# A change to a kernel

A Trainium2 kernel in raw Bass. Each change is traced through the code before it is run; then its result is given, and at the end why.

## The inputs

From the reference program:

~~~python
D_MODEL = 1024
BATCH = 1
SEQ = 256
DEPTH = 1
EPS = 1e-6
GRID_W = 64
D_MIX = D_MODEL
GLA_HEADS = 4
GLA_DK = 64
GLA_DV = 128
GLA_KEY_WIDTH = GLA_HEADS * GLA_DK
GLA_WIDTH = GLA_HEADS * GLA_DV
GLA_GATE_RANK = 16
GLA_GATE_NORM = 16.0
GLA_CHUNK = 64
ATT_HEADS = 8
ATT_KV_HEADS = 2
ATT_HEAD_DIM = 64
ATT_WIDTH = ATT_HEADS * ATT_HEAD_DIM
ATT_KV_WIDTH = ATT_KV_HEADS * ATT_HEAD_DIM
Q_BLOCK = 128
ROPE_THETA = 10000.0
N_GROUPS = 8
EXPERTS_PER_GROUP = 8
N_EXPERTS = N_GROUPS * EXPERTS_PER_GROUP
TOP_K = 2
D_EXPERT = 512
MOE_BLOCK = 128
IN_SIZES = (GLA_KEY_WIDTH, GLA_KEY_WIDTH, GLA_WIDTH, GLA_WIDTH,
            GLA_GATE_RANK, GLA_GATE_RANK,
            ATT_WIDTH, ATT_KV_WIDTH, ATT_KV_WIDTH)
D_IN = 2336
N_MEM = 256
NORM_EPS = 1e-6
NEG_INF = -1e30
MIX_WIDTH = D_MODEL
MOBA_WIDTH = MIX_WIDTH // 2
RET_WIDTH = MIX_WIDTH - MOBA_WIDTH
MOBA_HEAD_DIM = 64
MOBA_HEADS = MOBA_WIDTH // MOBA_HEAD_DIM
MOBA_BLOCK = 256
MOBA_TOPK = 3
MOBA_Q_BLOCK = 32
def setup_inputs(seed=0):
    out = dict(first_inputs(seed))
    for name, value in second_inputs(seed + 1).items():
        if name != "x":
            out[name + "_2"] = value
    return out
def setup_inputs(seed=0):
    import zlib
    import numpy as np
    out = dict(_drawn_inputs(seed))
    spreads = {}
    factors = {'gla_up_fwd_bias': 2.936,
     'gla_out_gain': 3.78,
     'q_norm_gain': 2.859,
     'k_norm_gain': 2.768,
     'b_group': 4.863,
     'b_expert': 5.897,
     'att_out_gain': 4.025,
     'norm2_gain': 2.816}
    for name, (base, spread) in spreads.items():
        noise = np.random.default_rng([zlib.crc32(name.encode()), seed]).standard_normal(out[name].shape)
        drawn = base * np.exp(spread * noise) if base else spread * noise
        out[name] = __import__('jax').numpy.asarray(drawn.astype(out[name].dtype))
    for name, factor in factors.items():
        out[name] = (out[name] * factor).astype(out[name].dtype)
    return out
~~~

## The kernel

This version passes the check below. Parts that the changes do not touch are left out, as marked.

~~~python
from contextlib import ExitStack
import numpy as np
import concourse.bass as bass
from concourse import mybir
F32 = mybir.dt.float32
I32 = mybir.dt.int32
ALU = mybir.AluOpType
ACT = mybir.ActivationFunctionType
AX = mybir.AxisListType
P = 128
SEQ, D = 256, 1024
TT = SEQ // P
# ... lines 13 to 15 left out
GATE_NORM = 16.0
GQA_H, GQA_KV, HD = 8, 2, 64
NG, EPG, NE, F_EXP = 8, 8, 64, 512
# ... lines 19 to 38 left out
RING, SLOT = 6, 4096
TOK = 32
BATCH = 4
# ... lines 42 to 47 left out
PRE_UNITS = 8
FAR = 4096.0
GQA_PAIRS = [(0, 2), (1, 3), (4, 6), (5, 7)]
MOE_UNITS = [(part, q) for q in range(BATCH) for part in ("gate", "up", "down")]
assert len(MOE_UNITS) == 2 * RING
def shape_constants():
# ... lines 54 to 57 left out
    half = GLA_CHUNK // 2
# ... lines 59 to 62 left out
    cols = {
# ... lines 64 to 68 left out
        "slot": np.tile(np.arange(TOK), (P, 1)),
# ... lines 70 to 84 left out
    at, n = {}, 0
    for name, a in cols.items():
        at[name] = (n, n + a.shape[1])
# ... lines 88 to 111 left out
def build(nc, t_in, consts, out):
    c1_at, c2_at = consts["c1_at"], consts["c2_at"]
    with ExitStack() as ctx:
# ... lines 115 to 121 stand in the diff
                ("n", "mix mix2 pc pf"),
                ("tp", "n1 mm mix n2 pm mix2 pc pf"),
                ("Ta", "n1 mm mix n2 pm mix2 pc cmix pf"),
                ("Tv", "n1 mm mix n2 pm mix2 pc cmix pf")):
# ... lines 126 to 141 left out
        for signal in ("sc", "nm", "exp", "scaled", "ptp", "PT", "pv"):
            for stage, base in (("gqa", 0), ("moba", 8), ("cross", 14)):
                counted[f"{stage}_{signal}"] = ("attention_" + signal, base, 1)
        for signal, name in (("gs_mm", "sc"), ("gs_tp", "ptp"), ("gs_act", "exp"), ("gs_dve", "PT")):
            counted[signal] = ("attention_" + name, 22, 1)
        for signal, base in (("gu_mm", 0), ("down_mm", 2 * GU_FIRST), ("down_fin", 2 * GU_FIRST + 4)):
            counted[signal] = ("ffn_mm", base, 1)
# ... lines 149 to 154 stand in the diff
        SUM_AT["co"] = SUM_AT["cq"] + 5
        counted["in2_T"], counted["down_T"] = ("down_T", 0, 1), ("down_T", SUM_AT["co"] + 5, 1)
# ... lines 157 to 180 left out
        def S(name):
            name = counted.get(name, (name,))[0]
            if name not in sems:
                sems[name] = ctx.enter_context(nc.semaphore(name))
            return sems[name]
        def at(name, value):
            _, base, stride = counted.get(name, (name, 0, 1))
            return S(name), base + stride * value
        ring = sb("ring", RING * SLOT)
        x = sb("x", TT * D).rearrange("p (t d) -> p t d", t=TT)
        xn = sb("xn", TT * D).rearrange("p (t d) -> p t d", t=TT)
        xT_ = sb("xT", KD * SEQ)
        xT = xT_.rearrange("p (k s) -> p k s", k=KD)
        mix_ = sb("mix", TT * D)
        mix = mix_.rearrange("p (t d) -> p t d", t=TT)
# ... lines 196 to 201 left out
        col_gain = sb("col_gain", 7 * KD).rearrange("p (r k) -> p r k", r=7)
# ... lines 203 to 206 left out
        def C1(name, lo=0, hi=None):
            a, b = c1_at[name]
            return c1[:, a + lo:(b if hi is None else a + hi)]
        def C2(name, lo=0, hi=None):
            a, b = c2_at[name]
            return c2[:, a + lo:(b if hi is None else a + hi)]
        ident = C1("ident")
        bank = [ctx.enter_context(nc.psum_tensor(f"bank{i}", [P, 512], F32)) for i in range(8)]
# ... lines 215 to 217 left out
        def slot(g):
            return ring[:, (g % RING) * SLOT:(g % RING + 1) * SLOT]
# ... lines 220 to 263 left out
        r8 = [temp(16).rearrange("p (t e) -> p t e", t=TT) for _ in range(6)]
        rg = [temp(16).rearrange("p (t e) -> p t e", t=TT) for _ in range(4)]
        rs = [temp(TT) for _ in range(12)]
# ... lines 267 to 395 left out
        def post_slot(u):
            return slot(POST_SLOTS[u % POST_RING])
        def post_wait(eng, u):
            eng.wait_ge(*at(f"w2_in{u % POST_RING}", 32 * (u // POST_RING + 1)))
# ... lines 400 to 413 stand in the diff
                sp.wait_ge(*at(*slot_read[g - RING]))
                u = OUT_G.index(g)
                sp.dma_start(slot(g).rearrange("p (k c) -> p k c", k=KD), chunks(t_in["w_out"][0])[:, :, 512 * u:512 * (u + 1)]
                             ).then_inc(S(f"w1_in{g % RING}"), 16)
            def moe_load(u, expert):
# ... lines 419 to 424 stand in the diff
                sp.dma_start(dst[:, :, 0:h], w[:, :, 0:h]).then_inc(S(f"moe_in{RING - 1}"), 16)
                sp.dma_start(dst[:, :, h:], w[:, :, h:]).then_inc(S("moe_half"), 16)
            def moe_slot_free(u, done):
                part, q = MOE_UNITS[u - RING]
                n = done + q + 1 if u >= RING else done - BATCH + q + 1
                sp.wait_ge(*at({"gate": "moe_g", "up": "moe_gu", "down": "moe_d"}[part], n))
            def experts_of(b, u):
                return bass.ds(b * BATCH + MOE_UNITS[u][1], 1)
            rows = chunks(t_in["w_ckv_2"][0])
# ... lines 434 to 439 stand in the diff
                else:
                    sp.wait_ge(*at(*slot_read[PRE_UNITS + u - RING]))
                moe_load(u, bass.ds(MOE_UNITS[u][1], 1))
                if u == 1:
                    sp.wait_ge(*at("mm_tp", TT))
                    resident(row_gain[:, 0, :], 6, 1, 0, "ckw_in")
                    sp.wait_ge(*at("rest_mm", 2))
                    sp.wait_ge(*at("gqa_qk", 1))
                    resident(c1[:, dead:dead + D], 7, 1, 0, "ckw_in")
                if PRE_UNITS + u - RING == SCRATCH:
                    sp.wait_ge(*at("mix_n", TT))
                    resident(aux[:, 0:4 * D], 0, 4, D, "cvw_in")
# ... lines 452 to 461 stand in the diff
                for u in range(RING, 2 * RING):
                    moe_slot_free(u, b * BATCH)
                    moe_load(u, experts_of(b, u))
                for u in range(RING):
# ... lines 466 to 473 left out
            sp.wait_ge(*at("rounds_ready", 1))
# ... lines 475 to 483 left out
            for u, (src, view, signal, value) in enumerate(post):
                if u < POST_RING:
                    part, q = MOE_UNITS[RING + (POST_SLOTS[u] - G2) % RING]
                    sp.wait_ge(S("moe_d" if part == "down" else "moe_gu"), rounds * NE + (q + 2 - BATCH))
                else:
                    sp.wait_ge(*at(post[u - POST_RING][2], post[u - POST_RING][3]))
                dst = view(post_slot(u))
                if isinstance(src, tuple):
                    for w in range(2):
                        sp.dma_start(dst[:, :, w, :], src[w]).then_inc(S(f"w2_in{u % POST_RING}"), 16)
                else:
                    h = src.shape[1] // 2
                    sp.dma_start(dst[:, 0:h, :], src[:, 0:h, :]).then_inc(S(f"w2_in{u % POST_RING}"), 16)
                    sp.dma_start(dst[:, h:, :], src[:, h:, :]).then_inc(S(f"w2_in{u % POST_RING}"), 16)
            for n, (t, lo, hi) in enumerate(((0, 0, D), (1, 0, 512), (1, 512, D))):
                sp.wait_ge(*at("ffn_x", n + 1))
                sp.dma_start(out_rows[:, t, lo:hi], x[:, t, lo:hi]).then_inc(S("stored"), 16)
            sp.wait_ge(*at("stored", 16 * 3))
        @block.gpsimd
        def _(pool):
            def load(dst, src, name):
                pool.dma_start(dst, src).then_inc(S(name), 16)
# ... lines 506 to 529 left out
                rstd_tile("n1", t, 0)
# ... lines 531 to 554 left out
                rstd_tile("n2", t, 4)
            pool.wait_ge(*at("gate_sum", 1))
            pool.tensor_tensor(r8[4], r8[1], rs[5].unsqueeze(2).to_broadcast([P, TT, EPG]), ALU.mult).then_inc(S("pool_chain"), 1)
            pool_chain[0] += 1
            pool.wait_ge(*at("pool_chain", pool_chain[0]))
            pool.tensor_tensor(gate_of.rearrange("p t (g e) -> p t g e", g=NG), rg[2].unsqueeze(3).to_broadcast([P, TT, NG, EPG]),
                               r8[4].unsqueeze(2).to_broadcast([P, TT, NG, EPG]), ALU.mult).then_inc(S("gates"), 1)
# ... lines 562 to 567 left out
                rstd_tile("pm", t, 38)
# ... lines 569 to 594 left out
        def _(pe):
            def transposes(name, src, t, b0=None):
# ... lines 597 to 599 left out
                for k in range(KD):
                    i = pe.transpose(bank[b0 + k // 4][:, (k % 4) * P:(k % 4 + 1) * P],
                                     src[:, t, k * P:(k + 1) * P], ident)
                i.then_inc(S(f"{name}_tp"), 1)
# ... lines 604 to 609 stand in the diff
            def product(name, lhsT, u, t, w, n=512, third=None, rows=None):
                for k in range(KD):
# ... lines 612 to 624 left out
            def linear_T(name, g, rhsT, j0=0, tiles=slice(0, SEQ), middle=None, free=None):
                w = post_slot(g).rearrange("p (k c) -> p k c", k=KD)
                lo, hi = tiles.start, tiles.stop
# ... lines 628 to 639 left out
            def cross_attention(lag):
# ... lines 641 to 673 left out
                for n in range(units + lag + 1):
                    if n < units:
                        scores(n)
                    if lag <= n < units + lag:
# ... lines 678 to 698 stand in the diff
                            if k == KD - 1:
                                i.then_inc(S("in_mm"), 1)
                            yield
            in_steps = in_products()
            def project(n):
# ... lines 704 to 710 stand in the diff
                if t == 0:
# ... lines 712 to 718 stand in the diff
                i = pe.transpose(bank[6][0:32, t * P:(t + 1) * P], proj[:, t, C_Z:C_Z + 32], ident)
            i.then_inc(S("zT_tp"), 1)
            pe.wait_ge(*at("colgain_in", 112))
            pe.transpose(bank[7][:, 0:7 * KD + 4], gain_rows, ident[0:7 * KD + 4, 0:7 * KD + 4]).then_inc(S("colgain_tp"), 1)
            project(6)
# ... lines 724 to 829 left out
            def out_part(u, t, part, gla_first=False):
                w = slot(OUT_G[u]).rearrange("p (k c) -> p k c", k=KD)
                pe.wait_ge(*at(f"w1_in{OUT_G[u] % RING}", 32))
                if part == "att":
                    pe.wait_ge(*at("att_o", t + 1))
                else:
                    wait_T("mix", t)
                for k in (range(4, KD) if part == "att" else range(4)):
                    a = att_oT[t][:, k - 4, :] if part == "att" else xT[:, k, t * P:(t + 1) * P]
                    i = pe.matmul(bank[product_bank("out", u, t)][:, :], a, w[:, k, :], start=(k == (0 if gla_first else 4)),
# ... lines 840 to 845 stand in the diff
                    if r == 0:
                        pe.wait_ge(*at("rest_exp", odd + 1))
# ... lines 848 to 936 left out
            def route(t, ks):
                if t == 0:
                    wait_T("n2", 0)
# ... lines 940 to 949 left out
            second_rows(0)
            out_part(1, 1, "att", True)
# ... lines 952 to 957 stand in the diff
                    i = pe.matmul(bank[2 + half][:, (k % 4) * P:(k % 4 + 1) * P], xn[:, t, k * P:(k + 1) * P], sel[:, t, :],
                                  start=(t == 0 and k % 4 == 0), stop=(t == TT - 1), skip_group_check=True)
                return i
            pe.wait_ge(*at("picked", 1))
# ... lines 962 to 968 stand in the diff
                first_gather(0, half)
# ... lines 970 to 976 stand in the diff
                first_gather(1, half).then_inc(S("moe_xg_mm"), 1)
# ... lines 978 to 986 left out
            with pe.Fori(0, rounds) as c, pe.Fori(0, NB) as b:
                it = c * NB + b
                def arrive(part, q):
                    u = MOE_UNITS.index((part, q))
                    pe.wait_ge(*at(f"moe_in{u % RING}", it * 32 + 16 * (u // RING + 1)))
# ... lines 992 to 1002 left out
                def memory_rows(q):
                    t, keys = q % 2, q // 2
                    weights, n, c = (ck_weights, CK_COLS, P + t * CK_COLS) if keys else (cv_weights, CV_COLS, t * CV_COLS)
                    if q == 0:
                        pe.wait_ge(*at("cvw_in", 48))
# ... lines 1008 to 1010 left out
                    for k in range(KD):
                        i = pe.matmul(bank[4][:, c:c + n], memT[:, k, t * P:(t + 1) * P],
# ... lines 1013 to 1018 stand in the diff
                        pe.wait_ge(*at("moe_y_a", it * (2 * BATCH) + 2 * q - 2))
                        pe.wait_ge(*at("moe_y_v", it * (2 * BATCH) + 2 * q - 2))
                    for k in range(4):
                        for m in range(4):
                            i = pe.matmul(bank[6 + q % 2][TOK * m:TOK * (m + 1), 0:SEQ],
# ... lines 1024 to 1026 left out
                def down_half(half):
                    q, w = BATCH - 1, slot(PRE_UNITS + 2 * RING - 1).rearrange("p (k c) -> p k c", k=4)
                    if half == 0:
                        arrive("down", q)
                        pe.wait_ge(*at("moe_hT", it * BATCH + q + 1))
# ... lines 1032 to 1042 stand in the diff
                def combine(t, half):
                    pe.wait_ge(*at("moe_y_a", it * (2 * BATCH) + 2 * BATCH - 1 + half))
                    pe.wait_ge(*at("moe_y_v", it * (2 * BATCH) + 2 * BATCH - 1 + half))
# ... lines 1046 to 1049 left out
                for q in range(BATCH):
# ... lines 1051 to 1068 left out
                    if q == 2:
                        memory_rows(3)
# ... lines 1071 to 1078 stand in the diff
            def unit_of(g):
                return post_slot(g).rearrange("p (k c) -> p k c", k=KD)
# ... lines 1081 to 1098 left out
            def in2_seven(u):
                (b11, b12, b21, b22), (t1, t2, t4) = in2_parts(u)
                s1, s2, s3, s4 = in2_S
                x00, x01, _, x11 = [gs_x[t][j] for t in range(TT) for j in range(2)]
# ... lines 1103 to 1300 left out
            def cq_products():
                (b11, b12, b21, b22), (t1, t2, t4) = in2_parts("cq")
                s1, s2, s3, s4 = in2_S
                x00, x01, _, x11 = [gs_x[t][j] for t in range(TT) for j in range(2)]
# ... lines 1305 to 1333 left out
            def co_products():
                (b11, b12, b21, b22), (t1, t2, t4) = in2_parts("co")
                s1, s2, s3, s4 = co_S
                x00, x01, _, x11 = [gs_x[t][j] for t in range(TT) for j in range(2)]
# ... lines 1338 to 1370 left out
            def gate_up_turn(i):
                _, quads, e11 = gate_up_buffers(i)
# ... lines 1373 to 1453 left out
        def _(act):
            A = nc.scalar.activation
            act_chain = [0]
            def link(i):
                i.then_inc(S("act_chain"), 1)
                act_chain[0] += 1
                act.wait_ge(*at("act_chain", act_chain[0]))
# ... lines 1461 to 1464 left out
            def square(name, src, col, junk, t):
                A(junk[:, t, :], src[:, t, :], ACT.Square, accum_out=stat[:, col + t:col + t + 1]
                  ).then_inc(S(f"{name}_ss"), 1)
            def evac_T(name, gain=None, dst=xT, tiles=range(TT), b0=(4, 6)):
                for t in tiles:
# ... lines 1470 to 1473 left out
                    else:
                        for k in range(4):
                            i = A(dst[:, k, t * P:(t + 1) * P], src[:, k * P:(k + 1) * P], ACT.Copy,
                                  scale=col_gain[:, gain, k:k + 1])
# ... lines 1478 to 1483 left out
            for r, name in enumerate(("g_pre_mix_2", "g_mem_2", "g_pre_cross_2", "g_pre_ffn_2",
                                      "norm2_gain", "final_gain")):
                act.dma_start(gain_rows[KD * (r + 1):KD * (r + 2), :], (t_in[name] if name == "final_gain" else t_in[name][0]).rearrange("(k p) -> k p", p=P)
                              ).then_inc(S("colgain_in"), 16)
            act.dma_start(gain_rows[7 * KD:7 * KD + 4, :], t_in["att_out_gain"][0].rearrange("(k p) -> k p", p=P)
                          ).then_inc(S("colgain_in"), 16)
            act.wait_ge(*at("colgain", 1))
# ... lines 1491 to 1498 stand in the diff
            act.wait_ge(*at("n1_rstd", 1))
            def in_evac(u):
                c, n = IN_UNITS[u]
                act.wait_ge(*at("in_mm", 2 * u + 1))
                A(proj[:, 0, c:c + n], bank[0][:, 0:n], ACT.Copy, scale=stat[:, 0:1]).then_inc(S("in_ev0"), 1)
# ... lines 1504 to 1522 left out
            for di in range(2):
                for ch in range(2):
# ... lines 1525 to 1530 left out
                    A(key_exp[:, i4, :, :].rearrange("p i t c -> p (i t) c")[:, :, o:o + GLA_CHUNK], b[:, :, 0, :], ACT.Exp,
                      scale=-1.0 / GATE_NORM).then_inc(S("sum_exp"), 1)
            for di in range(2):
                act.wait_ge(*at("rest_mm", di + 1))
                A(key_rest[:, di, :, :].rearrange("p t c -> p (t c)"), bank[6 + di][:, :], ACT.Exp,
                  scale=1.0 / GATE_NORM).then_inc(S("rest_exp"), 1)
# ... lines 1537 to 1540 left out
            for r in range(2):
                A(gqa_qT[:, 2 * r:2 * r + 2, :].rearrange("p r s -> p (r s)"), bank[2 + r][:, :], ACT.Copy,
                  scale=HD ** -0.5).then_inc(S("gqa_T"), 1)
# ... lines 1544 to 1552 left out
            def gla_copies(t):
                act.wait_ge(*at("gla_o", t + 1))
                for odd in range(2):
                    src = bank[6 + odd][:, 0:2 * P].rearrange("p (r d) -> p r d", r=2)
                    for dst, f, name in ((o_gla[:, t, :], ACT.Copy, "gla_oc"), (gate_tmp[:, 1, t, :], ACT.Square, "gla_sq")):
                        A(dst.rearrange("p (r o d) -> p r o d", r=2, o=2)[:, :, odd, :], src, f).then_inc(S(name), 1)
# ... lines 1559 to 1583 left out
            def second_evac(half):
                act.wait_ge(*at("n2_tp", 2 + half))
                for k in range(4):
                    i = A(xT[:, 4 * half + k, P:2 * P], bank[6 + half][:, k * P:(k + 1) * P], ACT.Copy,
                          scale=col_gain[:, 5, 4 * half + k:4 * half + k + 1])
                i.then_inc(S("n2_Ta"), 1)
            for t in range(TT):
# ... lines 1591 to 1597 stand in the diff
                    second_evac(1)
                act.wait_ge(*at("n2_rstd", t + 1))
                A(xn[:, t, :].rearrange("p (k q) -> p q k", k=KD), x[:, t, :].rearrange("p (q k) -> p q k", k=KD), ACT.Copy,
                  scale=stat[:, 4 + t:5 + t]).then_inc(S("n2_n"), 1)
            act.wait_ge(*at("route_d", 1))
            A(rg[1], rg[0], ACT.Exp).then_inc(S("route_e"), 1)
            act.wait_ge(*at("route_d", 2))
            A(r8[4], r8[2], ACT.Exp).then_inc(S("route_e"), 1)
# ... lines 1606 to 1617 left out
            with act.Fori(0, rounds) as c, act.Fori(0, NB) as b:
                it = c * NB + b
                def last_rows(half):
                    act.wait_ge(*at("moe_d" if half else "moe_d0", (it * BATCH + BATCH) if half else it + 1))
# ... lines 1622 to 1628 stand in the diff
                for q in range(BATCH):
                    rows_at = bass.ds(b * CV_COLS, CV_COLS)
                    homes = [(moe_v[:, :, rows_at], kept_v), (moe_k[:, :, rows_at], kept_k)]
                    homes = [(home, kept.rearrange("p (t c) -> p t c", t=TT)) for home, kept in homes]
                    if q == 2:
                        act.wait_ge(*at("cvw_in", 48))
# ... lines 1635 to 1650 left out
                    for m in (0, 2):
                        A(y_batch[TOK * q:TOK * (q + 1), SEQ * m:SEQ * (m + 1)],
                          bank[6 + q % 2][TOK * m:TOK * (m + 1), 0:SEQ], ACT.Copy).then_inc(S("moe_y_a"), 1)
            for t in range(TT):
                act.wait_ge(*at("pm_tp", 2 * t + 1))
                for k in range(4):
                    i = A(xT[:, k, t * P:(t + 1) * P], bank[4 + 2 * t][:, k * P:(k + 1) * P], ACT.Copy,
                          scale=col_gain[:, 1, k:k + 1])
# ... lines 1659 to 1662 left out
            def evac_even(name, n, dst_of, bank_of, scale=1.0):
                for u in range(n):
                    act.wait_ge(*at(f"{name}_mm", 2 * u + 1))
                    A(dst_of(u), bank_of(u), ACT.Copy, scale=scale).then_inc(S(f"{name}_ev0"), 1)
            def two_chunks(dst, j):
                return dst[:, 2 * j:2 * j + 2, :].rearrange("p k s -> p (k s)")
            squares("pm", x, 38, mix, lambda t: act.wait_ge(*at("x_final", t + 1)))
            def in2_first(u):
# ... lines 1671 to 1674 left out
                A(proj2[:, 1, c:c + SEQ], in2_bank[u][0][:, 0:SEQ], ACT.Copy, scale=r[1]).then_inc(S("in2_ev0"), 1)
            def in2_second(u):
                c, r = IN2_UNITS[u], [in2_scale[:, t:t + 1] for t in range(TT)]
                act.wait_ge(*at("in2_mm", IN2_MM[u] + 3))
                A(proj2[:, 0, c:c + SEQ], in2_bank[u][0][:, 0:SEQ], ACT.Copy, scale=r[0]).then_inc(S("in2_ev0"), 1)
            def in2_evac(u):
# ... lines 1681 to 1683 left out
                A(proj2[:, 0, IN2_UNITS[u]:IN2_UNITS[u] + 512], bank[0][:, :], ACT.Copy, scale=in2_scale[:, 0:1]).then_inc(S("in2_ev0"), 1)
# ... lines 1685 to 1703 left out
            for r in range(2):
                act.wait_ge(*at("m_tp", r + 1))
                A(two_chunks(m_qT, r), bank[2 + r][:, :], ACT.Copy, scale=HD ** -0.5).then_inc(S("m_T"), 1)
# ... lines 1707 to 1778 left out
            A(two_chunks(c_qT, 0), bank[0][:, :], ACT.Copy, scale=CROSS_D ** -0.5).then_inc(S("cq_ev0"), 1)
# ... lines 1780 to 1827 left out
            for n, c in enumerate(LAST_PARTS):
                act.wait_ge(*at("down_ev1", n + 1))
                A(xn[:, 1, c], y[:, 1, c], ACT.Square, scale=D ** -0.5, accum_out=stat[:, 114 + n:115 + n]).then_inc(S("last_ss"), 1)
        @block.vector
        def _(dve):
            V = nc.vector
            dve_chain = [0]
            V.memset(xn[:, 0, 0:P], 0.0).then_inc(S("clock_in"), 1)
            def link(i):
                i.then_inc(S("dve_chain"), 1)
                dve_chain[0] += 1
                dve.wait_ge(*at("dve_chain", dve_chain[0]))
# ... lines 1840 to 1848 left out
            def evac_T(name, gain=None, dst=xT, tiles=range(TT), b0=(4, 6)):
                for t in tiles:
# ... lines 1851 to 1854 left out
                    else:
                        i = V.tensor_tensor(dst[:, 4:8, t * P:(t + 1) * P], src[:, :].rearrange("p (k s) -> p k s", k=4),
                                            col_gain[:, gain, 4:8].unsqueeze(2).to_broadcast([P, 4, P]), ALU.mult)
                    i.then_inc(S(f"{name}_Tv"), 1)
# ... lines 1859 to 1869 stand in the diff
                dve.wait_ge(*at("in_mm", 2 * u + 2))
                V.tensor_scalar(proj[:, 1, c:c + n], bank[1][:, 0:n], stat[:, 1:2], None, ALU.mult
# ... lines 1872 to 1876 left out
            dve.wait_ge(*at("colgain_tp", 2))
            V.tensor_copy(att_col, bank[7][:, 7 * KD:7 * KD + 4])
            link(V.tensor_copy(col_gain[:, 1:, :].rearrange("p r k -> p (r k)"), bank[7][:, KD:7 * KD]))
            V.tensor_tensor(col_gain[:, 1, :], col_gain[:, 1, :], col_gain[:, 6, :], ALU.mult).then_inc(S("colgain"), 1)
# ... lines 1881 to 1893 left out
            for t in range(TT):
                dve.wait_ge(*at("gate_ln", t + 1))
                V.scalar_tensor_tensor(la[:, t, :], bank[6 + t][:, :], 0.0, gate_tmp[:, 0, t, :], ALU.min,
                                       ALU.subtract).then_inc(S("la"), 1)
# ... lines 1898 to 1944 left out
            def gqa_max(n):
                t, h = n // 4, GQA_PAIRS[n % 4][0]
                dve.wait_ge(*at("gqa_sc", n + 1))
                V.tensor_reduce(negmax[:, 8 * t + h:8 * t + h + 3:2], bank[2 + n % 2][:, :].rearrange("p (j s) -> p j s", j=2),
                                AX.X, ALU.max, negate=True).then_inc(S("gqa_nm"), 1)
# ... lines 1950 to 2060 left out
            evac_T("n2", 5, tiles=(0,))
# ... lines 2062 to 2068 left out
            V.tensor_scalar(slots_now, C1("slot"), -float(TOK), None, ALU.add).then_inc(S("moe_round"), 1)
            add_out("out", 1, 1)
            lg, le = logits[:, :, 0:NG], logits[:, :, NG:]
            def over(v, n):
                return v.unsqueeze(2).to_broadcast([P, TT, n])
            def pick(t, between=None):
# ... lines 2075 to 2095 left out
                V.scalar_tensor_tensor(picked[:, t, :].rearrange("p (g e) -> p g e", g=NG),
                                       r8[3][:, t, :].unsqueeze(1).to_broadcast([P, NG, EPG]), 1.5,
                                       group.unsqueeze(2).to_broadcast([P, NG, EPG]), ALU.is_lt, ALU.mult).then_inc(S("picked"), 1)
# ... lines 2099 to 2110 left out
            def select(b):
                for t in range(TT):
                    i = V.tensor_tensor(sel[:, t, :].rearrange("p (q j) -> p q j", q=BATCH),
# ... lines 2114 to 2128 stand in the diff
                            moe_gain[:, 0:4].unsqueeze(2).to_broadcast([P, 4, P]), ALU.mult).then_inc(S("moe_xg_a"), 1)
            V.tensor_scalar(place[:, :, NE:], place[:, :, 0:BATCH], -float(TOK), None, ALU.add)
            dve.wait_ge(*at("route_e", 1))
            V.tensor_reduce(rs[3], rg[1], AX.X, ALU.add)
# ... lines 2133 to 2136 left out
            V.reciprocal(rs[5], rs[5]).then_inc(S("gate_sum"), 1)
            rounds = dve.value_load(rounds_i[0:1, 0:1], min_val=1, max_val=MAX_ROUNDS)
            def gathered(it):
                dve.wait_ge(*at("moe_xg_mm", it * 2 + 2))
                V.tensor_tensor(xg[:, 4:8, :], bank[3][:, :].rearrange("p (k s) -> p k s", k=4),
                                moe_gain[:, 4:8].unsqueeze(2).to_broadcast([P, 4, P]), ALU.mult).then_inc(S("moe_xg_v"), 1)
            dve.wait_ge(*at("gates", 1))
            with dve.Fori(0, rounds) as c:
                V.tensor_scalar(slots_now, slots_now, float(TOK), None, ALU.add).then_inc(S("moe_round"), 1)
                dve.wait_ge(*at("moe_round", c + 2))
                V.tensor_scalar(first_round, first_round, -1.0, 0.0, ALU.add, ALU.max)
                with dve.Fori(0, NB) as b:
# ... lines 2149 to 2159 left out
                    select(bass.ds(b * BATCH + BATCH, BATCH))
                    def last_rows(half):
                        dve.wait_ge(*at("moe_d" if half else "moe_d0", (it * BATCH + BATCH) if half else it + 1))
# ... lines 2163 to 2169 stand in the diff
                        xs = x[:, t, half * 512:(half + 1) * 512]
                        dve.wait_ge(*at("moe_cmb", it * 4 + n + 1))
                        V.tensor_tensor(xs, xs, bank[2 * t + half][:, :], ALU.add).then_inc(S("moe_xadd"), 1)
                    for q in range(BATCH):
# ... lines 2174 to 2186 left out
                        for m in (1, 3):
                            V.tensor_copy(y_batch[TOK * q:TOK * (q + 1), SEQ * m:SEQ * (m + 1)],
                                          bank[6 + q % 2][TOK * m:TOK * (m + 1), 0:SEQ]).then_inc(S("moe_y_v"), 1)
# ... lines 2190 to 2206 left out
            for t in range(TT):
                dve.wait_ge(*at("pm_tp", 2 * t + 2))
                V.tensor_tensor(xT[:, 4:8, t * P:(t + 1) * P], bank[5 + 2 * t][:, :].rearrange("p (k s) -> p k s", k=4),
                                col_gain[:, 1, 4:8].unsqueeze(2).to_broadcast([P, 4, P]), ALU.mult).then_inc(S("pm_Tv"), 1)
# ... lines 2211 to 2214 left out
            def in2_sums(u, *parts):
                (b11, b12, b21, b22), (t1, t2, t4) = in2_parts(u)
                for part in parts:
                    if part == "t1":
                        post_wait(dve, SEVEN_UNIT.get(u, u))
                        V.tensor_tensor(t1, b12, b11, ALU.subtract).then_inc(S("in2_T"), 1)
                    elif part == "t2":
                        dve.wait_ge(*in2_sum(u, "t1"))
                        V.tensor_tensor(t2, b22, t1, ALU.subtract).then_inc(S("in2_T"), 1)
                    elif part == "b12":
                        V.tensor_tensor(b12, b22, b12, ALU.subtract).then_inc(S("in2_T"), 1)
                    else:
                        dve.wait_ge(*in2_sum(u, "t2"))
                        V.tensor_tensor(t4, b21, t2, ALU.subtract).then_inc(S("in2_T"), 1)
# ... lines 2229 to 2270 left out
            def rope(c0, nh, hw, name, between=None):
                v = proj2[:, :, c0:c0 + nh * HD].rearrange("p t (h d) -> p t h d", d=HD)
                lo, hi = v[:, :, :, 0:hw], v[:, :, :, hw:2 * hw]
# ... lines 2274 to 2640 left out
def kernel(**inputs):
# ... lines 2642 to 2644 left out
    arrays, t_in = {}, {}
# ... lines 2646 to 2649 left out
        t_in[name] = dram(f"in_{name}_dram", np.ascontiguousarray(inputs[name]))
# ... lines 2651 to 2657 left out
~~~

## The check

Each version is built for the chip and then run in the instruction-level simulator with its race detector on. The run must end, and the outputs must be finite and agree with the reference within bounds. A version can fail by a data race, a semaphore race, a deadlock, NaN or inf, wrong values, a read of memory that it has not written, or a refusal by the build. The simulator fills memory that was never written with NaN and refuses most reads of bytes that still belong to an earlier tile.

## Change 1, to the kernel above

~~~diff
--- before.py
+++ after.py
@@ -115,7 +115,7 @@
         def sb(name, cols, dt=F32):
             return ctx.enter_context(nc.sbuf_tensor(name, [P, cols], dt))
         sems, counted = {}, {}
-        STAGE_COUNTS = {("pm", "tp"): 4, ("n2", "tp"): 3, ("n2", "Ta"): 3, ("n2", "Tv"): 1}
+        STAGE_COUNTS = {("n1", "Tv"): 3, ("pm", "tp"): 4, ("n2", "tp"): 3, ("n2", "Ta"): 3, ("n2", "Tv"): 1}
         for signal, stages in (
                 ("ss", "n1 mm att n2 fin pm om+pc oc+pf of"),
                 ("rstd", "n1 mm gqa att n2 fin pm ret om+pc oc+pf of"),
@@ -149,6 +149,7 @@
         for signal, name, base in (("w1_second", "late_in0", 0), ("w1_third", "late_in1", 0),
                                    ("w2_in3", "late_in0", 16), ("w2_in4", "late_in1", 16)):
             counted[signal] = (name, base, 1)
+        counted["moe_head"], counted["out_gla"] = ("w1_in1", 32, 1), ("colgain_tp", 2, 1)
         FIRST_QUARTERS = ("w1_first", "w1_second", "w1_third", "w1_in0")
         SUM_AT = {u: 4 * i for i, u in enumerate(IN2_SEVEN)}
         SUM_AT["cq"] = 4 * len(IN2_SEVEN)
@@ -400,14 +401,17 @@
         block = ctx.enter_context(nc.Block())
         @block.sync
         def _(sp):
-            for t in range(TT):
+            def load_x(t):
                 sp.dma_start(x[:, t, :], x_rows[:, t, :]).then_inc(S(f"x_in{t}"), 16)
+            load_x(0)
             for g, (c, n) in enumerate(IN_UNITS):
                 src = chunks(t_in["w_in"][0])[:, :, c:c + n]
                 dst = slot(g)[:, 0:KD * n].rearrange("p (k c) -> p k c", k=KD)
                 if g == 0:
                     for k, signal in enumerate(FIRST_QUARTERS):
                         sp.dma_start(dst[:, 2 * k:2 * k + 2, :], src[:, 2 * k:2 * k + 2, :]).then_inc(S(signal), 16)
+                        if k == 0:
+                            load_x(1)
                 else:
                     sp.dma_start(dst, src).then_inc(S(f"w1_in{g}"), 16)
             for g in range(RING, PRE_UNITS):
@@ -419,6 +423,13 @@
                 part, _ = MOE_UNITS[u]
                 w = t_in["w_" + part][0, expert].rearrange("e (p k) c -> p (e k c)", p=P)
                 sp.dma_start(slot(PRE_UNITS + u), w).then_inc(S(f"moe_in{u % RING}"), 16)
+            def split_load(expert):
+                w = t_in["w_down"][0, expert].rearrange("e (p k) c -> p (e k c)", p=P)
+                dst, h = slot(PRE_UNITS + RING - 1), SLOT // 2
+                sp.wait_ge(*at("out_gla", 1))
+                sp.dma_start(dst[:, 0:h], w[:, 0:h]).then_inc(S("moe_head"), 16)
+                sp.wait_ge(*at("out_mm", TT + 2))
+                sp.dma_start(dst[:, h:], w[:, h:]).then_inc(S(f"moe_in{RING - 1}"), 16)
             def last_load(expert):
                 w = t_in["w_down"][0, expert].rearrange("e (p k) c -> p (e k) c", p=P)
                 dst, h = slot(PRE_UNITS + 2 * RING - 1).rearrange("p (k c) -> p k c", k=4), D // 2
@@ -434,6 +445,9 @@
             def resident(dst, k, n, c, signal):
                 sp.dma_start(dst.rearrange("p (k c) -> p k c", k=n), rows[:, k:k + n, c:c + D]).then_inc(S(signal), 16)
             for u in range(RING):
+                if u == RING - 1:
+                    split_load(bass.ds(MOE_UNITS[u][1], 1))
+                    break
                 if PRE_UNITS + u - RING == SCRATCH:
                     sp.wait_ge(*at("gla_o", TT))
                     sp.wait_ge(*at("gqa_pv", len(GQA_PAIRS) * TT))
@@ -452,10 +466,10 @@
                     resident(aux[:, 7168:8192], 1, 1, 0, "ckw_in")
                     resident(aux[:, 4096:6144], 2, 2, 0, "ckw_in")
                     resident(ck_rows, 4, 2, 0, "ckw_in")
+                    sp.wait_ge(*at("out_mm", TT))
+                    resident(mix_[:, :], 6, 2, D, "cvw_in")
             sp.wait_ge(*at("route_mm", TT))
-            sp.wait_ge(*at("n2_n", TT))
             resident(xT_[:, :], 4, 2, D, "cvw_in")
-            resident(mix_[:, :], 6, 2, D, "cvw_in")
             sp.wait_ge(*at("picked", TT))
             resident(aux[:, 6144:7168], 0, 1, 0, "ckw_in")
             with sp.Fori(0, NB - 1) as b:
@@ -604,6 +618,9 @@
             def keep_clock(n, free):
                 for _ in range(n):
                     pe.matmul(bank[free][:, 0:P], xn[:, 0, 0:P], xn[:, 0, 0:P], start=True, stop=True)
+            def keep_warm(n, free):
+                for _ in range(n):
+                    pe.matmul(bank[free][:, 0:P], ident, ident, start=True, stop=True)
             def wait_T(name, t):
                 pe.wait_ge(*at(f"{name}_Ta", t + 1))
                 pe.wait_ge(*at(f"{name}_Tv", t + 1))
@@ -678,21 +695,24 @@
                         turn(n - lag)
                     if n > lag:
                         values(n - lag - 1)
+            FIRST_ORDER = [(0, 0), (2, 0), (0, 1), (2, 1), (4, 0), (4, 1), (6, 0), (6, 1)]
             def in_products():
                 for u, (c, n) in enumerate(IN_UNITS):
                     w = slot(u)[:, 0:KD * n].rearrange("p (k c) -> p k c", k=KD)
                     if u > 0:
                         pe.wait_ge(*at(f"w1_in{u}", 16))
-                    for lo, t in ([(2 * q, t) for q in range(4) for t in range(TT)] if u == 0 else ((0, 0), (0, 1))):
+                    for lo, t in (FIRST_ORDER if u == 0 else ((0, 0), (0, 1))):
                         if u > 0:
                             pe.wait_ge(*at(f"in_ev{t}", u))
                         else:
-                            if lo == 0 or (lo, t) == (4, 1):
-                                pe.wait_ge(*at("n1_Ta" if (lo < 4) == (t == 0) else "n1_Tv", t + 1))
                             if t == 0:
                                 pe.wait_ge(*at(FIRST_QUARTERS[lo // 2], 16))
-                            if (lo, t) == (4, 0):
-                                pe.wait_ge(*at("n1_Tv", 1))
+                                if lo < 4:
+                                    pe.wait_ge(*at("n1_Tv", 1 + lo // 2))
+                            elif lo == 0:
+                                pe.wait_ge(*at("n1_Tv", 3))
+                            if lo == 4:
+                                pe.wait_ge(*at("n1_Ta", t + 1))
                         for k in range(lo, lo + 2 if u == 0 else KD):
                             i = pe.matmul(bank[t][:, 0:n], xT[:, k, t * P:(t + 1) * P], w[:, k, :], start=(k == 0),
                                           stop=(k == KD - 1))
@@ -704,7 +724,7 @@
                 for _ in range(n):
                     next(in_steps)
             pe.wait_ge(*at("clock_in", 1))
-            keep_clock(12, 0)
+            keep_clock(8, 0)
             pe.wait_ge(*at("c1_in", 16))
             for t in range(TT):
                 pe.wait_ge(*at(f"x_in{t}", 16))
@@ -712,7 +732,7 @@
                     pe.wait_ge(*at("firstgain_in", 16))
                     pe.transpose(bank[3][:, 0:KD], gain_rows[0:KD, :], ident[0:KD, 0:KD]).then_inc(S("colgain_tp"), 1)
                 transposes("n1", x, t, 4 + 2 * t)
-            project(24)
+                project(2 if t == 0 else 22)
             for t in range(TT):
                 pe.wait_ge(*at(f"in_ev{t}", 1))
             for t in range(TT):
@@ -840,6 +860,8 @@
                                   stop=(k == (KD - 1 if gla_first else 3)))
                 if part == ("att" if gla_first else "gla"):
                     i.then_inc(S("out_mm"), 1)
+                elif gla_first:
+                    i.then_inc(S("out_gla"), 1)
             def gla_scores(r):
                 pe.wait_ge(*at("gla_qk", 3 + r))
                 for odd in range(2):
@@ -952,6 +974,7 @@
             route(0, range(KD))
             second_rows(1)
             route(1, range(0, 4))
+            keep_warm(2, 2)
             route(1, range(4, KD))
             def first_gather(t, half):
                 for k in range(4 * half, 4 * half + 4):
@@ -962,7 +985,7 @@
             pe.matmul(bank[4][:, 0:NE], C1("before"), picked[:, 0, :], start=True, stop=True).then_inc(S("place_mm"), 1)
             pe.matmul(bank[5][:, 0:NE], C1("ones"), picked[:, 0, :], start=True, stop=False)
             pe.matmul(bank[7][:, 0:NE], C1("ones"), picked[:, 0, :], start=True, stop=False)
-            keep_clock(2, 6)
+            keep_warm(4, 6)
             pe.wait_ge(*at("n2_n", 1))
             pe.wait_ge(*at("moe_sel", 0))
             for half in range(2):
@@ -970,7 +993,7 @@
             pe.wait_ge(*at("picked", 2))
             pe.matmul(bank[5][:, 0:NE], C1("before"), picked[:, 1, :], start=False, stop=True).then_inc(S("place_mm"), 1)
             pe.matmul(bank[7][:, 0:NE], C1("ones"), picked[:, 1, :], start=False, stop=True).then_inc(S("total_mm"), 1)
-            keep_clock(2, 6)
+            keep_warm(3, 6)
             pe.wait_ge(*at("n2_n", TT))
             pe.wait_ge(*at("moe_sel", 1))
             for half in range(2):
@@ -1013,6 +1036,8 @@
                                       weights[k][:, bass.ds(b * n, n)], start=(k == 0), stop=(k == KD - 1))
                 def down(q):
                     arrive("down", q)
+                    if q == 1:
+                        pe.wait_ge(*at("moe_head", 16))
                     w = slot(PRE_UNITS + MOE_UNITS.index(("down", q))).rearrange("p (k c) -> p k c", k=4)
                     pe.wait_ge(*at("moe_hT", it * BATCH + q + 1))
                     if q >= 2:
@@ -1032,11 +1057,13 @@
                         pe.wait_ge(*at("moe_y_a", it * (2 * BATCH) + 2 * q - 2))
                         pe.wait_ge(*at("moe_y_v", it * (2 * BATCH) + 2 * q - 2))
                     else:
+                        pe.wait_ge(*at("moe_y_a", it * (2 * BATCH) + 2 * q))
+                        pe.wait_ge(*at("moe_y_v", it * (2 * BATCH) + 2 * q))
                         pe.wait_ge(*at("moe_half", it * 16 + 16))
                     for k in range(4):
                         for m in range(4):
                             c = 512 * half + P * m
-                            i = pe.matmul(bank[7][TOK * m:TOK * (m + 1), P * half:P * (half + 1)],
+                            i = pe.matmul(bank[7 - half][TOK * m:TOK * (m + 1), 0:P],
                                           hT[:, q % 2, TOK * k:TOK * (k + 1)], w[:, k, c:c + P],
                                           start=(k == 0), stop=(k == 3), tile_position=(0, TOK * m))
                     i.then_inc(S("moe_d" if half else "moe_d0"), 1)
@@ -1071,8 +1098,8 @@
                     if q < BATCH - 1:
                         down(q)
                 down_half(0)
+                down_half(1)
                 combine(0, 0)
-                down_half(1)
                 combine(1, 0)
                 combine(0, 1)
                 combine(1, 1)
@@ -1491,8 +1518,8 @@
             for t in range(TT):
                 act.wait_ge(*at("n1_tp", t + 1))
                 for k in range(4):
-                    i = A(xT[:, 4 * t + k, t * P:(t + 1) * P], bank[4 + 3 * t][:, k * P:(k + 1) * P], ACT.Copy,
-                          scale=col_gain[:, 0, 4 * t + k:4 * t + k + 1])
+                    i = A(xT[:, 4 + k, t * P:(t + 1) * P], bank[5 + 2 * t][:, k * P:(k + 1) * P], ACT.Copy,
+                          scale=col_gain[:, 0, 4 + k:5 + k])
                 i.then_inc(S("n1_Ta"), 1)
             squares("n1", x, 0, mix, lambda t: act.wait_ge(*at(f"x_in{t}", 16)))
             act.dma_start(c1[:, P + 32:], consts["c1"][:, P + 32:]).then_inc(S("c1_rest"), 16)
@@ -1591,7 +1618,7 @@
                 if t == 1:
                     second_evac(0)
                 act.wait_ge(*at(f"out_ev{t}", 2))
-                square("n2", x, 4, mix, t)
+                square("n2", x, 4, xn, t)
                 if t == 0:
                     evac_T("n2", 5, tiles=(0,))
                 else:
@@ -1622,7 +1649,7 @@
                     for m in (0, 2):
                         c0 = 512 * half + P * m
                         i = A(y_batch[TOK * (BATCH - 1):TOK * BATCH, c0:c0 + P],
-                              bank[7][TOK * m:TOK * (m + 1), P * half:P * (half + 1)], ACT.Copy)
+                              bank[7 - half][TOK * m:TOK * (m + 1), 0:P], ACT.Copy)
                     i.then_inc(S("moe_y_a"), 1)
                 act.wait_ge(*at("moe_selT_tp", it + 1))
                 A(sel_gateT, bank[5][:, 0:SEQ], ACT.Copy).then_inc(S("moe_selT"), 1)
@@ -1859,11 +1886,11 @@
             dve.wait_ge(*at("colgain_tp", 1))
             V.tensor_copy(col_gain[:, 0, :], bank[3][:, 0:KD]).then_inc(S("colgain"), 1)
             dve.wait_ge(*at("colgain", 1))
-            for t in range(TT):
-                k = slice(4 - 4 * t, 8 - 4 * t)
+            for t, lo, hi in ((0, 0, 2), (0, 2, 4), (1, 0, 4)):
                 dve.wait_ge(*at("n1_tp", t + 1))
-                V.tensor_tensor(xT[:, k, t * P:(t + 1) * P], bank[5 + t][:, :].rearrange("p (k s) -> p k s", k=4),
-                                col_gain[:, 0, k].unsqueeze(2).to_broadcast([P, 4, P]), ALU.mult).then_inc(S("n1_Tv"), 1)
+                V.tensor_tensor(xT[:, lo:hi, t * P:(t + 1) * P],
+                                bank[4 + 2 * t][:, lo * P:hi * P].rearrange("p (k s) -> p k s", k=hi - lo),
+                                col_gain[:, 0, lo:hi].unsqueeze(2).to_broadcast([P, hi - lo, P]), ALU.mult).then_inc(S("n1_Tv"), 1)
             dve.wait_ge(*at("n1_rstd", 2))
             def in_evac(u):
                 c, n = IN_UNITS[u]
@@ -2114,15 +2141,15 @@
                                         slots_now.unsqueeze(1).to_broadcast([P, BATCH, TOK]),
                                         place[:, t, b].unsqueeze(2).to_broadcast([P, BATCH, TOK]), ALU.is_equal)
                 i.then_inc(S("moe_sel"), 1)
-            V.tensor_tensor(rg[0], lg, over(rs[0], NG), ALU.subtract).then_inc(S("route_d"), 1)
-            link(V.tensor_reduce(rs[1], r8[0], AX.X, ALU.max))
-            V.tensor_tensor(r8[2], r8[0], over(rs[1], EPG), ALU.subtract).then_inc(S("route_d"), 1)
-            V.tensor_scalar(r8[5], r8[3], 1.5, None, ALU.is_lt)
             dve.wait_ge(*at("total_mm", 1))
             link(V.tensor_reduce(rs[2][0:1, 0:1], bank[7][0:1, 0:NE], AX.X, ALU.max))
             link(V.tensor_scalar(rounds_f[0:1, 0:7], C1("rounds")[0:1, :], rs[2][0:1, 0:1], 1.0, ALU.is_lt, ALU.add,
                                  accum_out=rounds_f[0:1, 7:8]))
             V.tensor_copy(rounds_i[0:1, 0:1], rounds_f[0:1, 7:8]).then_inc(S("rounds_ready"), 1)
+            V.tensor_tensor(rg[0], lg, over(rs[0], NG), ALU.subtract).then_inc(S("route_d"), 1)
+            V.tensor_scalar(r8[5], r8[3], 1.5, None, ALU.is_lt)
+            link(V.tensor_reduce(rs[1], r8[0], AX.X, ALU.max))
+            V.tensor_tensor(r8[2], r8[0], over(rs[1], EPG), ALU.subtract).then_inc(S("route_d"), 1)
             dve.wait_ge(*at("moegain_in", 16))
             dve.wait_ge(*at("moe_xg_mm", 1))
             V.tensor_tensor(xg[:, 0:4, :], bank[2][:, :].rearrange("p (k s) -> p k s", k=4),
@@ -2163,7 +2190,7 @@
                         for m in (1, 3):
                             c0 = 512 * half + P * m
                             i = V.tensor_copy(y_batch[TOK * (BATCH - 1):TOK * BATCH, c0:c0 + P],
-                                              bank[7][TOK * m:TOK * (m + 1), P * half:P * (half + 1)])
+                                              bank[7 - half][TOK * m:TOK * (m + 1), 0:P])
                         i.then_inc(S("moe_y_v"), 1)
                     def add(n):
                         half, t = n // 2, n % 2
~~~

### Trace

1. Hunks in order.
 - `STAGE_COUNTS` gains ("n1","Tv"): 3.
 - Aliases: `moe_head` on `w1_in1` base 32, `out_gla` on `colgain_tp` base 2.
 - SP: x tile 1 loads after the first weight quarter; `split_load` for MoE unit 5, with a `break`; `mix_` resident load moved earlier; wait on `n2_n` dropped.
 - PE: `keep_warm` on `ident`; `FIRST_ORDER` and its waits; `keep_clock(8, 0)`; project split 2+22; `out_gla` increment; `keep_warm` on banks 2 and 6; `moe_head` wait; second down half moved to bank 6, before `combine(0, 0)`.
 - ACT: n1 evacuation from banks 5 and 7; n2 square junk becomes `xn`; last rows from `bank[7 - half]`.
 - DVE: three n1 evacuations; rounds computed before the route differences; last rows from the new bank.

2. n1 evacuation. `transposes("n1", x, t, 4 + 2 * t)` puts k 0-3 in bank 4 (t=0) or 6 (t=1), and k 4-7 in bank 5 or 7. DVE reads `bank[4 + 2 * t]` at columns 0:256, 256:512, then bank 6 whole, into k 0-1, 2-3, 0-3. ACT reads `bank[5 + 2 * t]` into k 4-7. All 16 chunks are written once, and no bank has two readers.

3. `FIRST_ORDER` waits. (0,0): quarter 0, Tv 1. (2,0): quarter 1, Tv 2. (0,1): Tv 3, which covers (2,1) too. (4,0): quarter 2, Ta 1. (4,1): Ta 2. (6,0): quarter 3. (6,1): nothing further needed. Every operand has a wait. Tv counts 3 against the new table entry. `in_mm` rises at (6,0) then (6,1), so ACT still takes bank 0 on 1 and DVE bank 1 on 2.

4. Does the split projection lose matmuls? The `yield` sits in the k loop, so `project(2)` issues k=0,1 of tile 0 and `project(22)` the rest of 24. The early two need Tv 1, which needs n1_tp 1 and `colgain`; both are issued before them. `load_x(1)` waits on nothing, so no cycle forms.

5. `split_load`. Unit 5 is ("down", 1), slot 13 % 6 = 1, where g=7 held output weights. The first 2048 columns are k 0-3, exactly what a "gla" part reads; the rest is k 4-7, the "att" part. With gla_first the gla part increments `out_gla`, and the att part `out_mm`. The head waits colgain_tp >= 3 (two gain transposes plus this one); the tail waits out_mm 4. Could another "gla" read of this slot follow? The calls before `out_part(1, 1, "att", True)` are left out, so that order is not visible; the printed increment order is consistent with only the last part being gla_first.

6. `w1_in1` counts 16 (g=1), 32 (g=7), then 48 from the head. `down(1)` waits `moe_head` at 48 and `moe_in5` at 16 from the tail. Is the >= 32 wait of the late att part ambiguous? The gla part before it waited for 32 on the same engine, and the head starts only after that part completes, so the 32 was met by the older increments alone. In later trips unit 5 loads whole through `moe_load`, and 48 stays met.

7. What does `break` skip? For u=5 it skips the SCRATCH branches, the slot_read wait and `moe_load`. Counting lines from 434 puts the resident loads at 452 directly under the second SCRATCH test. Slot 7 held output weights rather than attention scratch, so that test belongs to an earlier u; the slot wait is replaced by the two in `split_load`.

8. Moved `mix_` load. It now waits `mix_n` and out_mm 2. The gla output parts need `wait_T("mix", t)`, and the order of the output parts is left out; the PE has likely read mix by out_mm 2. The other writer was the n2 square, now on `xn`; that is what the dropped `n2_n` wait protected. `xT_` is guarded by route_mm 2, after every n2 evacuation and route read. `cvw_in` still totals 48 from three DMAs, and readers wait for all 48. Out weights were queued earlier on SP, so waiting for out_mm cannot starve PE.

9. Square into `xn`. It starts at out_ev{t} 2, and the later `xn` write follows n2_rstd, hence the square. The gather reads `xn` after n2_n. Does PE still read `xn` for clocking? The printed late calls become `keep_warm` on `ident`. A clocking call between the third output part and the n2 transposes would conflict; those lines are left out. PE reads ahead of that output part are ordered through out_ev.

10. `keep_warm(2, 2)` writes bank 2 inside `route(1, ...)`. An out product there must have been added before `second_rows(1)` could transpose x. Route logits should not sit in bank 2, since `first_gather` starts on banks 2-3 after picked 1, while tile 1's logits can still be in use. Bank 6 was already the clock target, and `second_evac(0)` precedes route(1).

11. Last down halves. Half 0 in bank 7 waits y >= 8·it+4, so q=1 has left bank 7. Half 1 in bank 6 waits y >= 8·it+6, so q=2 has left bank 6 on both engines. With it=0 the counts go 6, 7, 8, and combines wait 7 and 8. Next trip, `down(0)` writes bank 6 without its own wait; PE has already passed `combine(1, 1)`, which required both 8s. Readers on ACT and DVE use `bank[7 - half]`, columns 0:P, matching the writer. Quadrants differ by m, so each start flag clears only its own tile.

12. Does placing half 1 before combine deadlock? It needs `moe_half`, loaded by SP, and evacuations of q ≤ 2, none of which needs this combine. It does not.

13. DVE reorder. `rg[0]` and `r8[2]` need rs[0], r8[0], ready from `pick`. rs[1] is linked before use. `r8[5]` now precedes that link, so it is finished. ACT receives `route_d` later; total_mm needs only picks on the PE path, and n2_n comes before the ACT waits on `route_d`. No cycle appears.

14. Weighing: no printed line gives a fault. The riskiest new access is the head DMA into slot 1 while att products still run; `sp.wait_ge(*at("out_gla", 1))` together with the k 0-3 / k 4-7 split closes it. Residual risk lies in unseen `keep_clock` reads of `xn` and the unseen order of output parts. The forecast is a pass, and a data race would be the likeliest failure.

Verdict before the run: it passes the check (chance of passing: 80 in 100).

### Result

The version passed the check. It also gave the right result on a Trainium2 chip.

## Why change 1 passed

A near version failed with a data race:

~~~text
PsumBankConflict: PSUM bank conflict (core 0): DVE READ(bank7) and the earlier PE WRITE(bank7) both use PSUM bank 7, partitions 32-63, and nothing orders them: the earlier instruction is PE instruction #810 and engine DVE is only synchronized with PE instructions through #800.
Prior Instruction I-1624 :  PE Matmult out=[dt.float32@bank7_set+16512:[[512, 32], [1, 128]]] in=[dt.float32@ring_set+6784:[[24576, 128], [1, 128]], dt.float32@big_set+3952:[[6144, 128], [1, 32]]] start_tensor_calc=False stop_tensor_calc=False tile_size=(128, 32) tile_position=(0, 32) 
[cut]
~~~

From that version to this one:

~~~diff
--- before.py
+++ after.py
@@ -1058,9 +1058,11 @@
                         pe.wait_ge(*at("moe_y_v", it * (2 * BATCH) + 2 * q - 2))
                     else:
+                        pe.wait_ge(*at("moe_y_a", it * (2 * BATCH) + 2 * q))
+                        pe.wait_ge(*at("moe_y_v", it * (2 * BATCH) + 2 * q))
                         pe.wait_ge(*at("moe_half", it * 16 + 16))
                     for k in range(4):
                         for m in range(4):
                             c = 512 * half + P * m
-                            i = pe.matmul(bank[7][TOK * m:TOK * (m + 1), P * half:P * (half + 1)],
+                            i = pe.matmul(bank[7 - half][TOK * m:TOK * (m + 1), 0:P],
                                           hT[:, q % 2, TOK * k:TOK * (k + 1)], w[:, k, c:c + P],
                                           start=(k == 0), stop=(k == 3), tile_position=(0, TOK * m))
@@ -1648,5 +1650,5 @@
                         c0 = 512 * half + P * m
                         i = A(y_batch[TOK * (BATCH - 1):TOK * BATCH, c0:c0 + P],
-                              bank[7][TOK * m:TOK * (m + 1), P * half:P * (half + 1)], ACT.Copy)
+                              bank[7 - half][TOK * m:TOK * (m + 1), 0:P], ACT.Copy)
                     i.then_inc(S("moe_y_a"), 1)
                 act.wait_ge(*at("moe_selT_tp", it + 1))
@@ -2189,5 +2191,5 @@
                             c0 = 512 * half + P * m
                             i = V.tensor_copy(y_batch[TOK * (BATCH - 1):TOK * BATCH, c0:c0 + P],
-                                              bank[7][TOK * m:TOK * (m + 1), P * half:P * (half + 1)])
+                                              bank[7 - half][TOK * m:TOK * (m + 1), 0:P])
                         i.then_inc(S("moe_y_v"), 1)
                     def add(n):
~~~

The easiest place to break is the pair `down_half(0)`, `down_half(1)`, now issued back to back. Before the change, `combine(0, 0)` stood between them. Its waits for `it * 8 + 7` on `moe_y_a` and `moe_y_v` meant both engines had finished reading half 0, so half 1 could reuse bank 7.

With that wait moved behind half 1, the near version still wrote half 1 to bank 7. Its message shows a PE write at 16512 = 32·512 + 128: partition 32, column 128, hence m = 1, half 1. DVE was synchronized only through #800, while that write is #810. The read is likely that of `last_rows(0)`, released by `moe_d0`.

Different columns do not help. The PSUM page puts the collision rule at bank × 32-partition quadrant, and the message applies it to bank 7, partitions 32-63.

Here `bank[7 - half][TOK * m:TOK * (m + 1), 0:P]` sends half 1 to bank 6, and both readers use the same expression. Bank 6 last held q = 2. The added waits for `it * (2 * BATCH) + 2 * q`, that is 8·it + 6, show that ACT and DVE have copied q = 0, 1 and 2 out, two increments each. The next trip's bank 6 write follows `combine(1, 1)`, which waits for 8·it + 8.

The trace in hindsight. The forecast was right. Step 11 decided it: its 4, 6, 7, 8 recount correctly. It never named the half 0 read against the half 1 write in bank 7, or the old protection by `combine(0, 0)`.

Step 7, "Slot 7 held output weights": `RING` is 6, so unit 7 is in slot 1. Step 13, "total_mm needs only picks on the PE path": PE first passes `pe.wait_ge(*at("n2_n", 1))` and the `moe_sel` wait.

Steps 5, 7, 8, 9, 10 and 13 rested partly on left-out lines: output part order, SCRATCH, `xn` reads, the logits' bank, `pick`. The pass shows no fault there for the tested run.

To carry over. When a PE write is moved ahead of a step whose waits covered reads of the same PSUM bank, list those waits and check every reader by bank and 32-partition quadrant, not by column. If the write goes to another bank instead, recount the wait that frees that bank's last readers.
